# A change to a kernel

A Trainium2 kernel in Tile. Each change is traced through the code before it is run; then its result is given, and at the end why.

## The reference

~~~python
import math
import jax, jax.numpy as jnp
from jax import lax
import numpy as np
D_MODEL = 1024
BATCH = 1
SEQ = 512
DEPTH = 2
HEAD_DIM = 64
ROPE_THETA = 10000.0
BLOCK = 128
NORM_EPS = 1e-6
NEG_INF = -1e30
DA_HEADS = D_MODEL // (2 * HEAD_DIM)
DA_QK = DA_HEADS * 2 * HEAD_DIM
DA_V = DA_HEADS * 2 * HEAD_DIM
WINDOW = 128
SW_HEADS = D_MODEL // HEAD_DIM
SW_KV_HEADS = 4
SW_GROUP = SW_HEADS // SW_KV_HEADS
FFN_HIDDEN = ((8 * D_MODEL // 3 + 255) // 256) * 256
N_A = DEPTH // 2
N_B = DEPTH - N_A
kernel_name = 'yoco_diffattn_swa_sink_hybrid'
def rms_norm(x, g):
    xf = x.astype(jnp.float32)
    y = xf * lax.rsqrt(jnp.mean(xf * xf, axis=-1, keepdims=True) + NORM_EPS)
    return (y * g.astype(jnp.float32)).astype(x.dtype)
def rope_tables(positions):
    inv = 1.0 / (ROPE_THETA ** (jnp.arange(0, HEAD_DIM, 2, dtype=jnp.float32) / HEAD_DIM))
    ang = positions.astype(jnp.float32)[..., None] * inv
    return jnp.cos(ang), jnp.sin(ang)
def apply_rope(x, cos, sin):
    extra = x.ndim - 3
    shp = cos.shape[:2] + (1,) * extra + cos.shape[-1:]
    c = cos.reshape(shp)
    s = sin.reshape(shp)
    x1, x2 = jnp.split(x.astype(jnp.float32), 2, axis=-1)
    return jnp.concatenate([x1 * c - x2 * s, x2 * c + x1 * s], axis=-1).astype(x.dtype)
def swiglu(h, w_gate_up, w_down):
    g, u = jnp.split(h @ w_gate_up, 2, axis=-1)
    return (jax.nn.silu(g) * u) @ w_down
def diff_attention(h, cos, sin, w_qkv, q_norm, k_norm, lam_p, subln, w_o, layer_idx):
    B, S, _ = h.shape
    lambda_init = 0.8 - 0.6 * math.exp(-0.3 * layer_idx)
    q, k, v = jnp.split(h @ w_qkv, [DA_QK, 2 * DA_QK], axis=-1)
    q = apply_rope(rms_norm(q.reshape(B, S, DA_HEADS, 2, HEAD_DIM), q_norm), cos, sin)
    k = apply_rope(rms_norm(k.reshape(B, S, DA_HEADS, 2, HEAD_DIM), k_norm), cos, sin)
    v = v.reshape(B, S, DA_HEADS, 2 * HEAD_DIM)
    lp = lam_p.astype(jnp.float32)
    lam = jnp.exp(jnp.sum(lp[0] * lp[1])) - jnp.exp(jnp.sum(lp[2] * lp[3])) + lambda_init
    scale = 1.0 / math.sqrt(HEAD_DIM)
    nb = S // BLOCK
    qb = jnp.moveaxis(q.reshape(B, nb, BLOCK, DA_HEADS, 2, HEAD_DIM), 1, 0)
    kpos = jnp.arange(S)
    def one_block(args):
        qblk, i = args
        s = jnp.einsum('bqhcd,bkhcd->bhcqk', qblk, k).astype(jnp.float32) * scale
        qpos = i * BLOCK + jnp.arange(BLOCK)
        causal = kpos[None, :] <= qpos[:, None]
        p = jax.nn.softmax(jnp.where(causal, s, NEG_INF), axis=-1)
        a = p[:, :, 0] - lam * p[:, :, 1]
        return jnp.einsum('bhqk,bkhe->bqhe', a.astype(v.dtype), v)
    o = lax.map(one_block, (qb, jnp.arange(nb)))
    o = jnp.moveaxis(o, 0, 1).reshape(B, S, DA_HEADS, 2 * HEAD_DIM)
    o = rms_norm(o, subln) * (1.0 - lambda_init)
    return o.reshape(B, S, DA_V) @ w_o
def shared_kv(x, cos, sin, kv_norm, w_kv, k_norm):
    B, S, _ = x.shape
    k, v = jnp.split(rms_norm(x, kv_norm) @ w_kv, 2, axis=-1)
    k = apply_rope(rms_norm(k.reshape(B, S, SW_KV_HEADS, HEAD_DIM), k_norm), cos, sin)
    v = v.reshape(B, S, SW_KV_HEADS, HEAD_DIM)
    nb = S // WINDOW
    def band(t):
        tp = jnp.pad(t, ((0, 0), (WINDOW, 0), (0, 0), (0, 0))).reshape(B, nb + 1, WINDOW, SW_KV_HEADS, HEAD_DIM)
        return jnp.concatenate([tp[:, :-1], tp[:, 1:]], axis=2)
    return band(k), band(v)
def swa_sink_attention(h, cos, sin, w_q, q_norm, sinks, w_o, kw, vw):
    B, S, _ = h.shape
    nb = S // WINDOW
    q = (h @ w_q).reshape(B, S, SW_KV_HEADS, SW_GROUP, HEAD_DIM)
    q = apply_rope(rms_norm(q, q_norm), cos, sin)
    qb = q.reshape(B, nb, WINDOW, SW_KV_HEADS, SW_GROUP, HEAD_DIM)
    s = jnp.einsum('bnqhgd,bnkhd->bnhgqk', qb, kw).astype(jnp.float32) * (1.0 / math.sqrt(HEAD_DIM))
    qi = jnp.arange(WINDOW)[:, None]
    kj = jnp.arange(2 * WINDOW)[None, :]
    in_band = (kj > qi) & (kj <= qi + WINDOW)
    valid = in_band[None] & ((jnp.arange(nb)[:, None, None] > 0) | (kj >= WINDOW)[None])
    s = jnp.where(valid[None, :, None, None], s, NEG_INF)
    sink = sinks.astype(jnp.float32).reshape(SW_KV_HEADS, SW_GROUP)[None, None, :, :, None, None]
    m = jnp.maximum(jnp.max(s, axis=-1, keepdims=True), sink)
    e = jnp.exp(s - m)
    p = e / (jnp.sum(e, axis=-1, keepdims=True) + jnp.exp(sink - m))
    o = jnp.einsum('bnhgqk,bnkhd->bnqhgd', p.astype(vw.dtype), vw)
    return o.reshape(B, S, SW_HEADS * HEAD_DIM) @ w_o
def setup_inputs(seed: int = 0) -> dict:
    key = jax.random.key(seed)
    ks = jax.random.split(key, 24)
    f32 = jnp.float32
    def w(k, shape, fan_in):
        return jax.random.normal(k, shape, f32) * (fan_in ** -0.5)
    def gain(k, shape):
        return 1.0 + 0.02 * jax.random.normal(k, shape, f32)
    x = jax.random.normal(ks[0], (BATCH, SEQ, D_MODEL), f32)
    offset = jax.random.randint(ks[1], (BATCH, 1), 0, 4096, dtype=jnp.int32)
    positions = jnp.arange(SEQ, dtype=jnp.int32)[None, :] + offset
    return {
        'x': x,
        'positions': positions,
        'attn_norm': gain(ks[2], (DEPTH, D_MODEL)),
        'ffn_norm': gain(ks[3], (DEPTH, D_MODEL)),
        'w_gate_up': w(ks[4], (DEPTH, D_MODEL, 2 * FFN_HIDDEN), D_MODEL),
        'w_down': w(ks[5], (DEPTH, FFN_HIDDEN, D_MODEL), FFN_HIDDEN),
        'da_w_qkv': w(ks[6], (N_A, D_MODEL, 2 * DA_QK + DA_V), D_MODEL),
        'da_q_norm': gain(ks[7], (N_A, 2, HEAD_DIM)),
        'da_k_norm': gain(ks[8], (N_A, 2, HEAD_DIM)),
        'da_lambda': 0.1 * jax.random.normal(ks[9], (N_A, 4, HEAD_DIM), f32),
        'da_subln': gain(ks[10], (N_A, 2 * HEAD_DIM)),
        'da_w_o': w(ks[11], (N_A, DA_V, D_MODEL), DA_V),
        'kv_norm': gain(ks[12], (D_MODEL,)),
        'w_kv': w(ks[13], (D_MODEL, 2 * SW_KV_HEADS * HEAD_DIM), D_MODEL),
        'k_norm': gain(ks[14], (HEAD_DIM,)),
        'sw_w_q': w(ks[15], (N_B, D_MODEL, SW_HEADS * HEAD_DIM), D_MODEL),
        'sw_q_norm': gain(ks[16], (N_B, HEAD_DIM)),
        'sw_sinks': 0.5 * jax.random.normal(ks[17], (N_B, SW_HEADS), f32),
        'sw_w_o': w(ks[18], (N_B, SW_HEADS * HEAD_DIM, D_MODEL), SW_HEADS * HEAD_DIM),
    }
def reference(x, positions, attn_norm, ffn_norm, w_gate_up, w_down, da_w_qkv, da_q_norm, da_k_norm,
              da_lambda, da_subln, da_w_o, kv_norm, w_kv, k_norm, sw_w_q, sw_q_norm, sw_sinks, sw_w_o):
    cos, sin = rope_tables(positions)
    kw = vw = None
    for l in range(DEPTH):
        h = rms_norm(x, attn_norm[l])
        if l < N_A:
            x = x + diff_attention(h, cos, sin, da_w_qkv[l], da_q_norm[l], da_k_norm[l],
                                   da_lambda[l], da_subln[l], da_w_o[l], l)
        else:
            if l == N_A:
                kw, vw = shared_kv(x, cos, sin, kv_norm, w_kv, k_norm)
                h = rms_norm(x, attn_norm[l])
            j = l - N_A
            x = x + swa_sink_attention(h, cos, sin, sw_w_q[j], sw_q_norm[j], sw_sinks[j], sw_w_o[j], kw, vw)
        x = x + swiglu(rms_norm(x, ffn_norm[l]), w_gate_up[l], w_down[l])
    return x
_drawn_inputs = setup_inputs
def setup_inputs(seed=0):
    import zlib
    import numpy as np
    out = dict(_drawn_inputs(seed))
    spreads = {}
    factors = {'ffn_norm': 3.415,
     'da_q_norm': 3.642,
     'da_k_norm': 3.502,
     'da_lambda': 3.51,
     'da_subln': 3.241,
     'kv_norm': 8.0,
     'k_norm': 8.0,
     'sw_q_norm': 8.0,
     'sw_sinks': 56.484}
    for name, (base, spread) in spreads.items():
        noise = np.random.default_rng([zlib.crc32(name.encode()), seed]).standard_normal(out[name].shape)
        drawn = base * np.exp(spread * noise) if base else spread * noise
        out[name] = __import__('jax').numpy.asarray(drawn.astype(out[name].dtype))
    for name, factor in factors.items():
        out[name] = (out[name] * factor).astype(out[name].dtype)
    return out
~~~

## The kernel

This version passes the check below. Parts that the changes do not touch are left out, as marked.

~~~python
import math
from contextlib import ExitStack
import concourse.bass as bass
import concourse.tile as tile
from concourse import mybir
from concourse.masks import make_identity
from concourse._compat import with_exitstack
F32 = mybir.dt.float32
F32R = mybir.dt.float32r
I32 = mybir.dt.int32
AF = mybir.ActivationFunctionType
ALU = mybir.AluOpType
AX = mybir.AxisListType
PSUM = bass.MemoryType.PSUM
P = 128
S = 512
NT = S // P
D = 1024
KT = D // P
HD = 64
FFN = 2816
NQ = FFN // 256
EPS = 1e-6
# ... lines 24 to 66 stand in the diff
        (41.8, U, 3, 0),
# ... lines 68 to 112 stand in the diff
def two_pi_parts():
    rest, parts = 2.0 * math.pi, []
    for _ in range(5):
        e = math.floor(math.log2(rest))
        step = 2.0 ** (e - 7)
        part = math.floor(rest / step) * step
        parts.append(part)
        rest -= part
    parts.append(rest)
    return parts
# ... lines 123 to 147 left out
):
    nc = tc.nc
    count = [0]
    def nm(s):
        count[0] += 1
        return f"{s}_{count[0]}"
    cp = ctx.enter_context(tc.tile_pool(name="cp", bufs=1))
    xp = ctx.enter_context(tc.tile_pool(name="xp", bufs=1))
    wp = ctx.enter_context(tc.tile_pool(name="wp", bufs=1))
# ... lines 157 to 160 left out
    pri = {"boost": BOOST, "evac": EVAC}
    def acc():
        return ps.tile([P, 512], F32, name=nm("acc"), tag="acc", bufs=4)
    def att(tag="tr"):
        return ps.tile([P, 512], F32, name=nm(tag), tag=tag, bufs=3 if tag == "tr" else 1)
    def small(shape, tag, bufs=2, dt=F32):
        return sp.tile(shape, dt, name=nm(tag), tag=tag, bufs=bufs)
# ... lines 168 to 196 left out
        with tc.high_priority(offset=2 * HOT):
# ... lines 198 to 223 left out
    def parts(unit, raw, h, gains=None, by_cols=False):
        a, b = raw.shape[1:]
        part = raw[:, :, h * b // 2:(h + 1) * b // 2] if by_cols else raw[:, h * a // 2:(h + 1) * a // 2, :]
        hi = wp.tile(list(part.shape), F32R, name=nm("hi"), tag="hi", bufs=HLB)
        lo = wp.tile(list(part.shape), F32R, name=nm("lo"), tag="lo", bufs=HLB)
# ... lines 229 to 240 left out
        with tc.high_priority(offset=pri["boost"]):
# ... lines 242 to 249 left out
        nc.tensor.matmul(dst, sh, mh, start=start, stop=False)
        nc.tensor.matmul(dst, sh, ml, start=False, stop=False)
        nc.tensor.matmul(dst, sl, mh, start=False, stop=stop)
    def split_evac(hi, lo, src):
        with tc.high_priority(offset=pri["evac"]):
            nc.scalar.copy(hi, src)
            nc.vector.tensor_tensor(lo, src, hi.bitcast(F32), op=ALU.subtract)
    def new_hT():
        hh = xp.tile([P, KT, S], F32R, name=nm("hTh"), tag="hTh", bufs=1)
        hl = xp.tile([P, KT, S], F32R, name=nm("hTl"), tag="hTl", bufs=1)
        return hh, hl
    def transpose_in(hT, src, t, h):
        pt = att()
# ... lines 263 to 267 left out
    def gemm(units_fn, hT, width, per_unit, post, hook=None):
        units = units_fn()
        pts = [acc() for _ in range(NT)]
# ... lines 271 to 303 left out
        for _ in gen:
# ... lines 305 to 316 left out
        ts = []
# ... lines 318 to 323 left out
    def head_stats(ap, ts, groups):
# ... lines 325 to 333 left out
        scl = small([P, 32], "hscl", bufs=2)[:, 0:n]
# ... lines 335 to 338 left out
    def rope(ap, t, groups, turns, stretch, nk, kscl, twice=True):
        w = groups * HD
        u = ap.tile([P, 512], F32, name=nm("u"), tag="u", bufs=3)[:, 0:w]
        td = ap.tile([P, 512], F32, name=nm("td"), tag="td", bufs=TDB)[:, 0:w]
# ... lines 343 to 345 left out
        out, src, by = stretch(td)
        nc.vector.tensor_tensor(out, src, by, op=ALU.mult)
        nc.vector.tensor_tensor(td, td, u, op=ALU.add)
        q, k = td[:, 0:w - nk * HD], td[:, w - nk * HD:w]
        if nk and not twice:
            k3 = k.rearrange("p (g e) -> p g e", e=HD)
            nc.vector.tensor_tensor(k3, k3, kscl.unsqueeze(2).to_broadcast([P, nk, HD]), op=ALU.mult)
            return td
        if nk:
            kd = ap.tile([P, 512], F32, name=nm("kd"), tag="kd", bufs=1)
            k2 = kd.rearrange("p (g a e) -> p g a e", a=2, e=HD)
            nc.vector.tensor_tensor(k2[:, :, 0, :], k.rearrange("p (g e) -> p g e", e=HD),
                                    kscl.unsqueeze(2).to_broadcast([P, nk, HD]), op=ALU.mult)
            nc.scalar.copy(k2[:, :, 1, :], k2[:, :, 0, :])
            k = kd
        return q, k
    def turn_cols(z, n):
        pt = att()
        for g in range(n):
# ... lines 365 to 379 stand in the diff
        src = pt.rearrange("p (g q) -> p g q", q=P)
        hi, lo = (z[:, :, t * P:(t + 1) * P] for z in kT)
        with tc.high_priority(offset=pri["evac"]):
            nc.scalar.copy(hi, src)
            nc.vector.tensor_tensor(lo, src, hi.bitcast(F32), op=ALU.subtract)
# ... lines 385 to 388 left out
    def o_block(units, pieces, t, ready=None):
        while ready and not ready():
            yield None
        for n in range(2):
            pt = acc()
# ... lines 394 to 400 left out
    class Flow:
# ... lines 402 to 405 left out
        def prep(self, ring, fn, after=-1):
            order = self.rings[ring]
            held = order[-self.size[ring]] if len(order) >= self.size[ring] else None
            order.append(len(self.preps))
            self.preps.append((fn, held, after))
            self.last.append(None)
            return ring, len(order) - 1
        def step(self, fn, *uses):
            for ring, k in uses:
                self.last[self.rings[ring][k]] = len(self.steps)
            self.steps.append((fn, uses))
            return len(self.steps) - 1
# ... lines 418 to 431 left out
    class Ffn:
# ... lines 433 to 443 left out
        def norm(self, t):
            if self.hT is None:
                self.hT = new_hT()
            with tc.high_priority(offset=HOT):
# ... lines 448 to 453 left out
                for h in range(2):
                    hs = slice(h * 512, (h + 1) * 512)
# ... lines 456 to 464 left out
        def up_tile(self, pt, unit, col, c0, c1):
            hT = self.hT
            for k in range(KT):
                hi, lo = unit[k // 4].halves[col]
                mm3(pt[:, c0:c1], hi[:, k % 4, :], lo[:, k % 4, :],
                    hT[0][:, k, c0:c1], hT[1][:, k, c0:c1], k == 0, k == KT - 1)
        def gate(self, dst, pg, pu):
            with tc.high_priority(offset=HOT):
                nc.scalar.activation(dst, pg, AF.Silu)
                nc.vector.tensor_tensor(dst, dst, pu, op=ALU.mult)
        def new_lf(self, q):
            self.lf[q] = self.fp.tile([P, 7, 256], F32, name=nm("lf"), tag="lf", bufs=3)
            return self.lf[q]
        def left(self, q):
            z = self.lf[q]
            tt = nc.vector.tensor_tensor
            tt(z[:, 4, :], z[:, 1, :], z[:, 3, :], op=ALU.add)
            tt(z[:, 5, :], z[:, 4, :], z[:, 0, :], op=ALU.subtract)
# ... lines 483 to 503 stand in the diff
            pts = self.pts = [acc() for _ in range(4)]
            for c0 in (0, 256):
                for m in range(4):
                    if c0 == 0 and m in lead:
                        lead[m]()
# ... lines 509 to 546 stand in the diff
                            self.load_g(q)
                return go
            def part(m, c, j):
                def go():
                    if j == 0:
                        banks.append(acc())
                    hi, lo = parts[m, c, j]
                    for k in range(4):
                        z = 4 * j + k
                        mm3(banks[-1], hi[:, k, :], lo[:, k, :], self.hT[0][:, z, :], self.hT[1][:, z, :],
                            z == 0, z == KT - 1)
                    if c and j:
                        lf = self.new_lf(q) if m == 0 else self.lf[q]
                        self.gate(lf[:, 2 * m:2 * m + 2].rearrange("p a q -> p (a q)"), *banks[-2:])
                        if m:
                            self.left(q)
                return go
# ... lines 564 to 568 left out
        def up7(self, flow, q):
            parts, st, bank = {}, {}, {}
            tt = nc.vector.tensor_tensor
            def sums12():
                r0, r1 = self.rs[q, 0], self.rs[q, 1]
                for n in range(2):
                    st[n] = wp.tile([P, 2, 4, P], F32, name=nm("raw"), tag="raw", bufs=RAWB)
                tt(st[0], r0[:, :, :, P:256], r1[:, :, :, P:256], op=ALU.add)
                tt(st[1], st[0], r0[:, :, :, 0:P], op=ALU.subtract)
            def source(f, c):
                if f in ("s1", "s2", "s4"):
                    return st[f == "s2"][:, c]
                return self.rs[q, f in ("12", "22")][:, c, :, P:256] if f in ("s3", "22") else \
# ... lines 582 to 588 stand in the diff
                    if (f, c) == ("s1", 1):
                        tt(r0[:, :, :, P:256], r0[:, :, :, 0:P], r0[:, :, :, P:256], op=ALU.subtract)
                    if (f, c) == ("s2", 1):
                        tt(st[0], r1[:, :, :, 0:P], st[1], op=ALU.subtract)
                    if (f, c) == ("s3", 1):
                        self.load_r(q + 1, 1)
                    if (f, c) == ("22", 1):
                        self.load_r(q + 2, 0)
                        self.load_g(q)
                return go
            def product(f, c, b, n, fresh):
                def go():
                    if fresh:
                        bank[b, c] = acc() if b == "X" else att("po") if (b, c) == ("Z", 1) else att()
                    hi, lo = parts[f, c]
                    bh, bl = self.block(n)
                    dst = bank[b, c][:, 0:256]
# ... lines 606 to 614 left out
                    with tc.high_priority(offset=HOT):
# ... lines 616 to 631 left out
                        if f == "s4":
                            d = uc[:, 1, :] if c else lf[:, 1, :]
                            tt(d, d, y, op=ALU.add)
                            if c:
                                tt(lf[:, 1:4:2, :], lf[:, 1:4:2, :], uc[:, 1:3, :], op=ALU.mult)
                            else:
                                nc.scalar.activation(lf[:, 1:4:2, :], lf[:, 1:4:2, :], AF.Silu)
                        if f == "22":
                            if c:
                                tt(lf[:, 2, :], lf[:, 2, :], x, op=ALU.mult)
                            else:
                                nc.scalar.activation(lf[:, 2, :], x, AF.Silu)
                    if (f, c) == ("22", 1):
                        self.left(q)
                return go
# ... lines 647 to 653 stand in the diff
            banks, rights, lefts = {}, {}, {}
            tt = nc.vector.tensor_tensor
# ... lines 656 to 668 stand in the diff
                    src = self.lf[q][:, (0, 2, 5, 4, 1, 6, 3)[s], :]
                    ah = self.fp.tile([P, 256], F32R, name=nm("ah"), tag="ah", bufs=AHB)
                    al = self.fp.tile([P, 256], F32R, name=nm("al"), tag="al", bufs=AHB)
                    nc.scalar.copy(ah, src)
                    tt(al, src, ah.bitcast(F32), op=ALU.subtract)
                    lefts[s, q] = ah, al
                return go
            def part(s, b, t, i, fresh, post):
                def go():
                    if fresh and i == 0:
                        if last:
                            banks[b, t] = att() if b == "Z" else acc()
                        else:
                            banks[b, t] = acc() if b == "Y" else att("po") if (b, t) == ("Z", 1) else att()
                    if i == 0 and hook.get(s) and t in hook[s]:
                        hook[s][t]()
                    bank, tk = banks[b, t], slice(t * P, (t + 1) * P)
                    (ah, al), (hi, lo) = lefts[s, qs[i]], rights[s, qs[i]]
                    for n, (l, r) in enumerate(((ah, hi), (ah, lo), (al, hi))):
                        nc.tensor.matmul(bank, l[:, tk], r, start=fresh and i == 0 and n == 0,
                                         stop=i == len(qs) - 1 and n == 2, skip_group_check=not fresh)
                    if i < len(qs) - 1:
                        return
                    for a, n, end in post:
                        tok = 2 * a + t
                        pieces = 2 if last == "out" and end and tok == 3 else 1
                        w = 512 // pieces
                        for c0 in range(0, 512, w):
                            cs = slice(n * 512 + c0, n * 512 + c0 + w)
                            with tc.high_priority(offset=HOT):
                                if last or not XDB:
                                    tt(xs[:, tok, cs], xs[:, tok, cs], bank[:, c0:c0 + w], op=ALU.add)
                                else:
                                    xd = self.fp.tile([P, 512], F32, name=nm("xd"), tag="xd", bufs=XDB)
                                    nc.scalar.copy(xd, bank)
                                    nc.gpsimd.dma_start(out=xs[:, tok, cs], in_=xd, accum_op=ALU.add)
# ... lines 705 to 710 stand in the diff
                ("X", False, ((0, 0, False),)),
                ("Y", True, ((1, 0, False),)),
                ("X", False, ((1, 0, True),)),
# ... lines 714 to 732 stand in the diff
            chunks = [(0, 1), (2, 3, 4), (5, 6, 7), (8, 9, 10)]
            for qs in chunks:
# ... lines 735 to 740 stand in the diff
        def first_pair(self):
            self.load_g(0)
            lf = self.new_lf(0)
            for m in range(2):
                self.gate(lf[:, 2 * m:2 * m + 2].rearrange("p a q -> p (a q)"), self.pts[2 * m], self.pts[2 * m + 1])
            self.left(0)
    hT = new_hT()
    def first_turn(k):
        if k >= KT:
            return
        pt = att()
        for t in range(NT):
            nc.tensor.transpose(pt[:, t * P:(t + 1) * P], xs[:, t, k * P:(k + 1) * P], ident)
        gk = gT[:, k:k + 1]
        with tc.high_priority(offset=HOT):
# ... lines 756 to 762 left out
    maskD = cp.tile([P, 512], F32, name="maskD")
# ... lines 764 to 826 left out
    class Pair:
# ... lines 828 to 858 left out
        def rope(self, i):
            if i >= NT:
                return
            t = self.ts[i]
# ... lines 863 to 866 left out
                return [(u[:, j, a], z[:, j, b], s[:, j, b].unsqueeze(1).to_broadcast([P, 2, 2, 32])) for j in range(2)]
            def stretch(td):
                td, z = (y.rearrange("p (j h e) -> p j h e", j=2, h=2) for y in (td, t))
                return td, z, Cd[:, i].unsqueeze(2).to_broadcast([P, 2, 2, P])
            self.td[i] = rope(self.ap, t, 8, turns, stretch, 4, self.scl[:, i, 4:8], False)
# ... lines 872 to 896 stand in the diff
            mx, sm, sb = self.mx, self.sm, self.sb[i]
            nc.vector.scalar_tensor_tensor(mx, mx, -1.0, self.scl[:, i, 0:4], op0=ALU.mult, op1=ALU.mult)
            for h in range(2):
                for c in range(2):
                    g = 2 * h + c
                    nc.scalar.activation(sb[h][:, c, 0:n], sb[h][:, c, 0:n], AF.Exp, bias=mx[:, g:g + 1],
                                         scale=self.scl[:, i, g:g + 1], accum_out=sm[:, g:g + 1])
            rs = small([P, 2], "rs2")
            nc.vector.reciprocal(rs, sm[:, 1::2])
            cl = small([P, 2], "cl")
            nc.vector.scalar_tensor_tensor(cl, rs, nlam, sm[:, 0::2], op0=ALU.mult, op1=ALU.mult)
            for h in range(2):
                p0, p1 = sb[h][:, 0, 0:n], sb[h][:, 1, 0:n]
# ... lines 910 to 915 left out
        def turn(self, i, h):
# ... lines 917 to 920 left out
            th, tl = self.aT[hf, h]
            pt = att()
            src = self.sb[i][h]
# ... lines 924 to 930 left out
        def weigh(self, hf, h):
# ... lines 932 to 934 left out
            th, tl = self.aT[hf, h]
# ... lines 936 to 972 left out
    with tc.tile_pool(name="da", bufs=1, reuse_waits="tile") as ap:
# ... lines 974 to 1028 left out
        def o_da(half, ts, ready=None):
# ... lines 1030 to 1034 left out
        at = [0]
        for p in range(4):
            pr = pairs[p]
            todo = sorted(late + [(z[0], 1) + z[1:] for z in pr.steps()], key=lambda z: z[:2])
            if p < 3:
# ... lines 1040 to 1042 left out
                todo = [z for z in todo if z[0] < 48]
# ... lines 1044 to 1059 left out
        for n, _ in enumerate(o_da(1, (3,))):
# ... lines 1061 to 1064 left out
    with tc.tile_pool(name="ffn0", bufs=1, reuse_waits="tile") as fp:
# ... lines 1066 to 1074 left out
            lead(1)()
        ffn.rest(fp, {6: {0: lead(2), 1: lead(3)}, "end": tail}, lambda t, ns: None)
    hT = nxt[0]
    pri.update(boost=SW_BOOST, evac=SW_EVAC)
    with tc.tile_pool(name="sw", bufs=1, reuse_waits="tile") as ap:
        gq = [gT[:, 8 + k:9 + k] for k in range(KT)]
# ... lines 1081 to 1092 stand in the diff
            nc.gpsimd.dma_start(out=gsw[:, 1, :], in_=k_norm.partition_broadcast(P))
            nc.gpsimd.affine_select(out=maskS[:, 0:P], in_=maskS[:, 0:P], pattern=[[1, P]],
                                    compare_op=ALU.is_gt, fill=NEG, base=0, channel_multiplier=-1)
            for e in range(2):
                nc.gpsimd.memset(vpad[e][:, :, 0::2, :].bitcast(F32), 0.0)
            tables(Cs, Ss, gsw, HD, nc.gpsimd, nc.gpsimd)
        def units_of(wv, c0, width, gains):
            step = 1024 // width
            def go():
                return [load_w([wv[:, k:k + step, c0:c0 + width]], step, width, gains[k:k + step]) for k in range(0, KT, step)]
            return go
        def heads(z):
            return z.rearrange("p (g e) -> p g e", e=HD)
# ... lines 1106 to 1113 left out
        def sw_rope(t, i, j, groups, kscl):
            C = Cs[:, i, j, :].unsqueeze(1).to_broadcast([P, groups, HD])
# ... lines 1116 to 1119 left out
        def k_post(pts):
            tk = []
            for t in range(NT):
                tt = ap.tile([P, 256], F32, name=nm("tk"), tag="tk", bufs=4)
# ... lines 1124 to 1126 left out
            ks = head_stats(ap, tk, 4)
            for t in range(NT):
                td["k", t] = sw_rope(tk[t], t, 1, 4, ks[:, t, :])[1]
        def v_post(pts):
            for t in range(NT):
                src = heads(pts[t][:, 0:256])
                dh = vpad[0][:, t, 1::2, :]
                with tc.high_priority(offset=HOT):
                    nc.scalar.activation(dh, src, AF.Copy, scale=rx[:, t:t + 1])
                    nc.vector.scalar_tensor_tensor(vpad[1][:, t, 1::2, :], src, rx[:, t:t + 1], dh.bitcast(F32),
                                                   op0=ALU.mult, op1=ALU.subtract)
            vdone.add(0)
        def place(u):
            ch, r = divmod(u, 8)
            i, kk = divmod(r, 2)
            return ch, i, kk, 2 * ch + kk, ((i - 1, i) if i else (0,))
# ... lines 1143 to 1173 stand in the diff
            nc.vector.scalar_tensor_tensor(mx, mx, -1.0, qscl, op0=ALU.mult, op1=ALU.mult)
            nc.vector.scalar_tensor_tensor(mx, sk, -1.0, mx, op0=ALU.mult, op1=ALU.min)
            es = small([P, 4], "es")
            nc.vector.tensor_tensor(es, sk, mx, op=ALU.add)
            for g in range(4):
                nc.scalar.activation(sb[:, g, 0:n], sb[:, g, 0:n], AF.Exp, bias=mx[:, g:g + 1], scale=qscl[:, g:g + 1],
                                     accum_out=sm[:, g:g + 1])
            nc.scalar.activation(es, es, AF.Exp)
            nc.vector.tensor_tensor(sm, sm, es, op=ALU.add)
            rs = small([P, 4], "rs")
            nc.vector.reciprocal(rs, sm)
            for g in range(4):
                nc.scalar.activation(sb[:, g, 0:n], sb[:, g, 0:n], AF.Copy, scale=rs[:, g:g + 1])
            soft[u] = sb
        pT, soft, kdone, vdone = {}, {}, set(), set()
        def turn_p(u, b):
            ch, i, kk, kv, blocks = place(u)
            if b >= len(blocks):
                return
            pt = att()
# ... lines 1194 to 1200 left out
        def weigh(u):
            ch, i, kk, kv, blocks = place(u)
# ... lines 1203 to 1227 left out
        def hook(k, t):
# ... lines 1229 to 1235 left out
            if k == 2:
                transpose_in(hT, xs[:, 1, :], 1, 1)
                transpose_in(hT, xs[:, 2, :], 2, 1)
            if k == 3:
                transpose_in(hT, xs[:, 3, :], 3, 1)
        run(gemm(units_of(wkv, 0, 256, gkv), hT, 256, 4, k_post, hook))
        def turn_k(t):
            k_evac(kT, t, turn_cols(td["k", t], 4))
            kdone.add(t)
        def hook(k, j):
            if j:
                return
            for t, at in enumerate(SW_K):
                if at == k:
                    turn_k(t)
# ... lines 1251 to 1258 stand in the diff
                     gemm(units_of(wqv, 512, 512, gq), hT, 512, 2, q_post(1))]
                    + [o_sw(0, t) for t in range(NT)] + [o_sw(1, t) for t in range(NT - 1)])
        now = 0.0
        for at, *z in sorted(todo, key=lambda z: z[0]):
            fill.pull(at - now)
            now = at
# ... lines 1265 to 1273 left out
        for n, _ in enumerate(o_sw(1, 3)):
# ... lines 1275 to 1279 left out
    with tc.tile_pool(name="ffn1", bufs=1, reuse_waits="tile") as fp:
# ... lines 1281 to 1290 left out
def kernel(**inputs):
# ... lines 1292 to 1298 left out
    for name in _INS + ['inv_freq']:
        a = _np.ascontiguousarray(inputs[name] if name in inputs else _inv_freq())
        arrays[f"in_{name}_dram"] = a
        args.append(nc.dram_tensor(f"in_{name}_dram", a.shape, _mybir.dt.from_np(a.dtype), kind="ExternalInput").ap())
    for i, (shape, dtype) in enumerate(_OUTS):
        dt = _mybir.dt.from_np(_np.dtype(dtype))
        args.append(nc.dram_tensor(f"out_{i}_dram", shape, dt, kind="ExternalOutput").ap())
# ... lines 1306 to 1309 left out
~~~

## The check

Each version is built for the chip and then run in the instruction-level simulator with its race detector on. The run must end, and the outputs must be finite and agree with the reference within bounds. A version can fail by a data race, a semaphore race, a deadlock, NaN or inf, wrong values, a read of memory that it has not written, or a refusal by the build. The simulator fills memory that was never written with NaN and refuses most reads of bytes that still belong to an earlier tile. Tile gives a tile its slot at its first write; tiles of one tag take their slots in the order in which the code first writes them, while other ready work may be reordered; a deadlock over slots is found when the kernel is built. The race detector takes semaphore waits and drains, with what follows from them, as order. Queue order serves between TensorE's matmuls and transposes, except in the row-tile case below; on another engine it does not order a compute instruction's write after an earlier compute instruction's read, whatever the distance. It also counts as data races, when nothing orders them, two engines on one PSUM bank and 32-partition quadrant, reads included; two matmuls from different row tiles of one tiling mode into one bank and quadrant; and two Pool instructions in which different Q7 cores both read or both write the same 16 partitions, the cores being counted from each operand's start partition. A wait on an engine's compute instruction covers its earlier compute instructions. Most reads of SBUF or PSUM bytes last written under another tensor's name are refused, padding included.

## Change 1, to the kernel above

~~~diff
--- before.py
+++ after.py
@@ -24,43 +24,46 @@
 NEG = -1e30
 SCALE = 0.125
 LAM0 = 0.8 - 0.6 * math.exp(-0.3 * 0)
-FAST = (2, 3, 5, 6, 8, 9)
-AHEAD = {'w': 4, 'a': 4}
-AHB = 5
+FAST = (2, 3, 4, 5, 6, 7, 8, 9, 10)
+AHEAD = {'w': 6, 'a': 5}
+AHB = 6
 WRAW = 3
 XDB = 0
-BOOST = 42
+DLO = (1, 4, 5)
+LATE = 5
+GS = 5
+NTH = 4
+FIRST = lambda nc: nc.sync
+BOOST = 18
 HOT = 1220
-EVAC = 17
+EVAC = 3
 RAWB = 2
 HLB = 8
 TDB = 2
 QB = 3
 AFTER_A = 2
 AFTER_V = 2
-NPRI = 759
-DA_FILL = 0.65
+NPRI = 184
+DA_FILL = 0.6339
 def DA_STEPS(T, C, U, W, N, B):
     return [
-        (0, T, 0),
-        (5, C, 0, 0),
+        (1.3, T, 0),
         (5.4, T, 1),
-        (5.78, C, 0, 1),
-        (7.16, C, 1, 0),
-        (11, C, 1, 1),
+        (6.4, C, 0, (0, 1)),
+        (9.7, C, 1, (0, 1)),
         (11.9, T, 2),
         (13.5, U, 0, 1),
-        (17.5, U, 0, 0),
-        (17.8, C, 2, 0),
+        (16, U, 0, 0),
+        (17.8, C, 2, (0,)),
         (19, T, 3),
-        (20.59, U, 1, 0),
-        (20.84, C, 2, 1),
-        (22.01, W, 0, 0),
+        (20.6, U, 1, 0),
+        (20.8, C, 2, (1,)),
+        (22, W, 0, 0),
         (23.1, U, 1, 1),
-        (24.5, C, 3, 0),
+        (24.5, C, 3, (0,)),
         (28.5, W, 0, 1),
         (30.5, N, 0),
-        (31.9, C, 3, 1),
+        (31.9, C, 3, (1,)),
         (32.5, U, 2, 0),
         (38.3, B, 0),
         (38.8, U, 2, 1),
@@ -68,45 +71,43 @@
         (42.8, U, 3, 1),
         (43, W, 1, 0),
         (43.1, W, 1, 1),
-        (47.84, N, 1),
-        (58.9, B, 1),
+        (47.8, N, 1),
+        (59.2, B, 1),
     ]
 def DA_STEPS3(T, C, U, W, N, B):
     return [
         (0, T, 0),
-        (3, C, 0, 0),
+        (3, C, 0, (0, 1)),
         (5, T, 1),
-        (6, C, 0, 1),
-        (10, C, 1, 0),
-        (12.5, C, 1, 1),
+        (9.1, C, 1, (0, 1)),
         (13, T, 2),
         (13.5, U, 0, 0),
         (15, U, 0, 1),
-        (16.2, C, 2, 0),
+        (16.2, C, 2, (0,)),
         (19, T, 3),
-        (20.3, C, 2, 1),
+        (19.7, U, 1, 0),
         (22.4, U, 1, 1),
-        (23.5, U, 1, 0),
-        (25, C, 3, 0),
+        (24.4, C, 2, (1,)),
+        (25.2, C, 3, (0,)),
         (26.3, W, 0, 0),
         (27.3, W, 0, 1),
         (30.9, N, 0),
-        (31.4, C, 3, 1),
+        (31.4, C, 3, (1,)),
         (35.8, U, 2, 1),
-        (36.16, B, 0),
+        (36.2, B, 0),
         (37.1, U, 2, 0),
         (39.4, U, 3, 0),
         (40.8, U, 3, 1),
         (42.8, W, 1, 0),
-        (43.34, W, 1, 1),
-        (48.57, N, 1),
-        (56.87, B, 1),
+        (43.3, W, 1, 1),
+        (48.6, N, 1),
+        (56.9, B, 1),
     ]
 DA_FILL3 = 0.4757
 SW_K = [4, 5, 6, 12]
-SW_AT = [5.2, 7.3, 8.7, 15.1, 16, 17.8, 8.8, 10.9, 12.3, 18.7, 19.6, 21.3, 10.1, 13.3, 14.8, 21.1, 22, 23.7, 14.7, 16.8, 18.3, 24.6, 25.5, 27.73, 16.7, 19.5, 20.9, 27.3, 28.2, 29.9, 21.66, 23.76, 25.16, 31.56, 32.46, 34.96, 26.5, 28.6, 30, 36.4, 37.3, 39, 31.1, 33.2, 34.6, 41, 41.9, 43.6, 37.3, 39.4, 40.8, 45.7, 48.1, 49.8, 39, 41.1, 42.5, 48.24, 49.8, 51.5, 43.1, 45.2, 46.6, 53.13, 53.9, 55.6, 45.6, 47.7, 49.1, 56.3, 56.83, 58.1, 49.9, 52, 53.4, 60.6, 61.36, 61.69, 52.53, 55.4, 56.8, 64, 64.1, 65.09, 57.5, 59.6, 61, 67.86, 68.3, 70.39, 61.5, 63.6, 65, 72.2, 72.3, 74.39]
-SW_R = [-0.4, 13.7, 14.24, 39.07, 43.47, 47.06]
-SW_F = 37.2
+SW_AT = [3.6, 8, 13.5, 14.4, 16.2, 6.5, 10, 16.4, 17.3, 19, 7.8, 12.2, 18.8, 19.7, 21.4, 12.4, 16, 22.3, 22.3, 25.4, 16.1, 20, 26.7, 27.6, 29.3, 21.1, 24.3, 31, 31.9, 34.4, 26.5, 29.7, 36.4, 36.4, 39, 31.1, 34.3, 41, 41, 43.6, 37.3, 40.8, 44.7, 46.3, 49.8, 39, 42.5, 47.2, 48, 51.5, 43.1, 46.6, 52.1, 53.9, 55.6, 43.7, 49.7, 55.3, 56.8, 58.1, 49.9, 53.4, 59.6, 60.2, 61.7, 50.9, 55.2, 62.2, 62.5, 63.4, 55.9, 59.4, 65.2, 66.7, 68.7, 58.4, 63.4, 69.5, 70.7, 72.7]
+SW_R = [-0.4, 13.7, 16.5, 39.1, 43.5, 47.1]
+SW_F = 34
 SW_BOOST = 43
 SW_EVAC = 50
 OSW = 8
@@ -365,15 +366,14 @@
             nc.tensor.transpose(pt[:, g * P:(g + 1) * P], z[:, g * P:(g + 1) * P], ident)
         return pt
     def q_evac(ap, pt):
-        q = ap.tile([P, 512], F32R, name=nm("q"), tag="q", bufs=QB)
-        src = pt[:, 0:256].rearrange("p (s q) -> p s q", q=P)
-        dst = q.rearrange("p (s j q) -> p s j q", j=2, q=P)
-        a, b = slice(0, HD), slice(HD, P)
-        with tc.high_priority(offset=pri["evac"]):
-            for j, (own, other) in enumerate(((a, b), (b, a))):
-                nc.scalar.copy(dst[own, :, j], src[own])
-                nc.vector.tensor_tensor(dst[other, :, j], src[own], dst[own, :, j].bitcast(F32), op=ALU.subtract)
+        q = [ap.tile([P, 256], F32R, name=nm("q"), tag=f"q{z}", bufs=QB) for z in "hl"]
+        split_evac(*q, pt[:, 0:256])
         return q
+    def half_rows(banks, cols, q, k):
+        for a, b in ((0, 0), (0, 1), (1, 0)):
+            for c in range(2):
+                rows = slice(c * HD, (c + 1) * HD)
+                nc.tensor.matmul(banks[c][:, cols], q[a][rows], k[b][rows], start=a + b == 0, stop=a == 1)
     def new_kT(ap, tag):
         return [ap.tile([P, 4, S], F32R, name=nm(tag), tag=f"{tag}{z}") for z in "hl"]
     def k_evac(kT, t, pt):
@@ -483,21 +483,25 @@
             tt(z[:, 1, :], z[:, 0, :], z[:, 1, :], op=ALU.subtract)
             tt(z[:, 6, :], z[:, 2, :], z[:, 5, :], op=ALU.subtract)
         def load_g(self, q):
-            g = self.gs[q] = self.fp.tile([P, 5, 512], F32, name=nm("g"), tag="g", bufs=3)
+            g = self.gs[q] = self.fp.tile([P, GS, 512], F32, name=nm("g"), tag="g", bufs=3)
             for r in range(2):
                 w = self.wd[:, 2 * q + r, :]
                 nc.sync.dma_start(out=g[:, r, :], in_=w[:, 512:1024])
                 nc.sync.dma_start(out=g[:, 2 + r, :], in_=w[:, 0:512])
-        def load_r(self, q, j):
+        def load_r(self, q, j, queue=nc.sync):
             if q < NQ:
                 r = self.rs[q, j] = self.fp.tile([P, 2, 4, 256], F32, name=nm("r"), tag="r", bufs=WRAW)
                 for c in range(2):
-                    nc.sync.dma_start(out=r[:, c], in_=self.wu[:, 4 * j:4 * j + 4, c * FFN + q * 256:c * FFN + (q + 1) * 256])
-        def split(self, src, shape):
+                    queue.dma_start(out=r[:, c], in_=self.wu[:, 4 * j:4 * j + 4, c * FFN + q * 256:c * FFN + (q + 1) * 256])
+        def split(self, src, shape, move=False):
             hi = wp.tile(shape, F32R, name=nm("hi"), tag="hi", bufs=HLB)
             lo = wp.tile(shape, F32R, name=nm("lo"), tag="lo", bufs=HLB)
+            if move:
+                nc.scalar.activation(lo, src, AF.Copy, scale=-1.0)
+                nc.gpsimd.dma_start(out=lo.bitcast(F32), in_=src, accum_op=ALU.add)
             nc.scalar.copy(hi, src)
-            nc.vector.tensor_tensor(lo, src, hi.bitcast(F32), op=ALU.subtract)
+            if not move:
+                nc.vector.tensor_tensor(lo, src, hi.bitcast(F32), op=ALU.subtract)
             return hi, lo
         def start(self, lead):
             gu = self.load_up(0)
@@ -509,38 +513,43 @@
                     self.up_tile(pts[m], gu[m % 2], m // 2, c0, c0 + 256)
         def tokens(self):
             fp, (hh, hl) = self.fp, self.hT
-            self.th, self.tl = (fp.tile([P, 4, 4, 256], F32R, name=nm(z), tag=z) for z in ("th", "tl"))
-            ra, rb = (fp.tile([P, 10, 256], F32, name=nm("g"), tag="g", bufs=3) for _ in range(2))
+            ra, rb = (fp.tile([P, 2 * GS, 256], F32, name=nm("g"), tag="g", bufs=3) for _ in range(2))
             b11, b12, b21, b22 = ra[:, 0:4], ra[:, 4:8], rb[:, 0:4], rb[:, 4:8]
             tt = nc.vector.tensor_tensor
             def whole(dst, k, t):
                 sl = (slice(None), slice(k, k + 4), slice(t, t + 256))
                 tt(dst, hh[sl].bitcast(F32), hl[sl].bitcast(F32), op=ALU.add)
             def put(n, src):
-                nc.scalar.copy(self.th[:, n], src)
-                tt(self.tl[:, n], src, self.th[:, n].bitcast(F32), op=ALU.subtract)
-            whole(b11, 0, 0)
-            whole(b12, 0, 256)
-            whole(b22, 4, 256)
-            whole(b21, 4, 0)
-            tt(b22, b22, b12, op=ALU.subtract)
-            tt(b12, b12, b11, op=ALU.subtract)
-            tt(b11, b22, b11, op=ALU.add)
-            put(0, b12)
-            put(1, b11)
-            tt(b21, b21, b11, op=ALU.subtract)
-            put(2, b22)
-            put(3, b21)
+                h, l = self.block(n)
+                nc.scalar.copy(h, src)
+                tt(l, src, h.bitcast(F32), op=ALU.subtract)
+            def sums():
+                tt(b22, b22, b12, op=ALU.subtract)
+                tt(b12, b12, b11, op=ALU.subtract)
+            def sums2():
+                tt(b11, b22, b11, op=ALU.add)
+                tt(b21, b21, b11, op=ALU.subtract)
+            self.later = lambda: put(6, b22)
+            yield whole(b11, 0, 0), whole(b12, 0, 256)
+            yield whole(b22, 4, 256), whole(b21, 4, 0)
+            yield sums()
+            yield put(3, b12), sums2()
+            yield put(4, b11)
+            yield put(5, b21)
+            if NTH == 4:
+                yield self.later()
         def block(self, n):
             if n < 3:
                 k, t = ((0, 0), (4, 0), (4, 256))[n]
                 return [z[:, k:k + 4, t:t + 256] for z in self.hT]
+            if n - 3 == NTH:
+                return [z[:, 0:4, 256:512] for z in self.hT]
             return self.th[:, n - 3], self.tl[:, n - 3]
         def up(self, flow, q):
             parts, banks = {}, []
             def make(m, c, j):
                 def go():
-                    parts[m, c, j] = self.split(self.rs[q, j][:, c, :, m * P:(m + 1) * P], [P, 4, P])
+                    parts[m, c, j] = self.split(self.rs[q, j][:, c, :, m * P:(m + 1) * P], [P, 4, P], (m, c, j) in DLO)
                     if m and c:
                         self.load_r(q + 1 + j, 1 - j)
                         if j:
@@ -582,7 +591,7 @@
                     self.rs[q, f == "12"][:, c, :, 0:P]
             def make(f, c):
                 def go():
-                    parts[f, c] = self.split(source(f, c), [P, 4, P])
+                    parts[f, c] = self.split(source(f, c), [P, 4, P], (f, c) in DLO)
                     r0, r1 = self.rs[q, 0], self.rs[q, 1]
                     if (f, c) == ("11", 1):
                         sums12()
@@ -647,7 +656,7 @@
             for f, c in (("11", 0), ("11", 1), ("s1", 0), ("s1", 1), ("s2", 0), ("s2", 1), ("12", 0), ("s3", 0),
                          ("s3", 1), ("12", 1), ("s4", 0), ("s4", 1), ("22", 0), ("22", 1)):
                 b, n, fresh = {"11": ("X", 0, True), "s1": ("Y", 3, True), "s2": ("X", 4, False), "12": ("Z", 1, True),
-                               "s3": ("X", 5, False), "s4": ("Y", 2, False), "22": ("X", 6, False)}[f]
+                               "s3": ("X", 6, False), "s4": ("Y", 2, False), "22": ("X", 5, False)}[f]
                 last = flow.step(product(f, c, b, n, fresh), flow.prep("w", make(f, c)))
             self.ready[q] = last
         def down(self, flow, qs, last, hook, done):
@@ -656,13 +665,16 @@
             def make_right(s, q):
                 def go():
                     g = self.gs[q]
-                    rights[s, q] = [z[:, 0, :] for z in self.split(g[:, (0, 1, 4, 0, 2, 3, 1)[s]:][:, 0:1, :], [P, 1, 512])]
-                    if s == 0:
-                        tt(g[:, 0, :], g[:, 2, :], g[:, 0, :], op=ALU.subtract)
-                        tt(g[:, 4, :], g[:, 3, :], g[:, 0, :], op=ALU.subtract)
+                    two = GS - 1 if GS == 6 else 0
+                    if s == 2:
+                        tt(g[:, two, :], g[:, 3, :], g[:, 4, :], op=ALU.subtract)
+                    src = (0, 1, two, 4, 2, 3, two)[s]
+                    rights[s, q] = [z[:, 0, :] for z in self.split(g[:, src:src + 1, :], [P, 1, 512], s in DLO)]
+                    if s == 1:
+                        tt(g[:, 4, :], g[:, 2, :], g[:, 0, :], op=ALU.subtract)
                         tt(g[:, 2, :], g[:, 3, :], g[:, 2, :], op=ALU.subtract)
-                    if s == 1:
-                        tt(g[:, 1, :], g[:, 1, :], g[:, 4, :], op=ALU.subtract)
+                    if s == 2:
+                        tt(g[:, two, :], g[:, 1, :], g[:, two, :], op=ALU.subtract)
                 return go
             def make_left(s, q):
                 def go():
@@ -705,6 +717,7 @@
                             if end and last:
                                 done(tok, cs)
                 return go
+            todo = []
             for s, (b, fresh, post) in enumerate((
                 ("X", True, ((0, 1, False),)),
                 ("Z", True, ((0, 1, True),)),
@@ -714,19 +727,27 @@
                 ("Y", False, ((0, 0, True),)),
                 ("X", False, ((1, 1, True),)),
             )):
-                uses = [(flow.prep("w", make_right(s, q)), flow.prep("a", make_left(s, q), self.ready[q])) for q in qs]
+                todo.append((s, b, fresh, post))
+            heads, n = LATE, len(qs) - 1
+            order = [(z, i) for z in todo[:heads] for i in range(n)] + [(z, n) for z in todo[:heads]] +                 [(z, i) for z in todo[heads:] for i in range(n + 1)]
+            for (s, b, fresh, post), i in order:
+                q = qs[i]
+                uses = flow.prep("w", make_right(s, q)), flow.prep("a", make_left(s, q), self.ready[q])
                 for t in range(2):
-                    for i in range(len(qs)):
-                        flow.step(part(s, b, t, i, fresh, post), *uses[i])
+                    flow.step(part(s, b, t, i, fresh, post), *uses)
             if "end" in hook:
                 flow.step(hook["end"])
         def rest(self, fp, hook, done, out=False):
             self.fp = fp
             self.lf, self.gs, self.rs, self.ready = {}, {}, {}, {0: -1}
+            self.th, self.tl = (fp.tile([P, NTH, 4, 256], F32R, name=nm(z), tag=z) for z in ("th", "tl"))
+            for z in ("ah", "al"):
+                fp.tile([P, 256], F32R, name=nm(z), tag=z, bufs=AHB)
             for q, j in ((1, 0), (1, 1), (2, 0)):
-                self.load_r(q, j)
+                self.load_r(q, j, FIRST(nc))
             if FAST:
-                self.tokens()
+                for _ in self.tokens():
+                    pass
             flow = Flow({"w": HLB, "a": AHB})
             flow.step(lambda: self.first_pair())
             self.ready[0] = 0
@@ -735,6 +756,8 @@
                 for q in qs:
                     if q:
                         (self.up7 if q in FAST else self.up)(flow, q)
+                        if q == 1 and NTH == 3:
+                            flow.step(lambda: self.later())
                 end = qs is chunks[-1]
                 self.down(flow, qs, end and ("out" if out else "mid"), hook if end else {}, done)
             flow.run()
@@ -872,25 +895,24 @@
         def flip(self, i):
             k_evac(self.qkT, i, turn_cols(self.td[i], 4))
             self.rope(i + 1)
-        def score(self, i, h):
+        def score(self, i, hs):
             n = (i + 1) * P
-            if h == 0:
+            if hs[0] == 0:
                 self.mx = small([P, 4], "mx")
                 self.sm = small([P, 4], "sm")
                 self.sb[i] = [self.ap.tile([P, 2, 512], F32, name=nm("s"), tag="s", bufs=4) for _ in range(2)]
             pts = [att() for _ in range(2)]
             tk = slice(i * P, (i + 1) * P)
-            for a, b in ((0, 0), (0, 1), (1, 0)):
+            cols = [slice(x * 256, x * 256 + n) for x in range(len(hs))]
+            for x, h in enumerate(hs):
+                half_rows(pts, cols[x], [z[:, h, tk] for z in self.qkT], [z[:, 2 + h, 0:n] for z in self.qkT])
+            for x, h in enumerate(hs):
                 for c in range(2):
-                    rows = slice(c * HD, (c + 1) * HD)
-                    nc.tensor.matmul(pts[c][:, 0:n], self.qkT[a][rows, h, tk], self.qkT[b][rows, 2 + h, 0:n],
-                                     start=a + b == 0, stop=a == 1)
-            for c in range(2):
-                with tc.high_priority(offset=pri["evac"]):
-                    nc.vector.tensor_tensor_reduce(
-                        out=self.sb[i][h][:, c, 0:n], in0=pts[c][:, 0:n], in1=maskD[:, 512 - n:512], scale=1.0,
-                        scalar=-3e38, op0=ALU.add, op1=ALU.max, accum_out=self.mx[:, 2 * h + c:2 * h + c + 1])
-            if h == 1:
+                    with tc.high_priority(offset=pri["evac"]):
+                        nc.vector.tensor_tensor_reduce(
+                            out=self.sb[i][h][:, c, 0:n], in0=pts[c][:, cols[x]], in1=maskD[:, 512 - n:512], scale=1.0,
+                            scalar=-3e38, op0=ALU.add, op1=ALU.max, accum_out=self.mx[:, 2 * h + c:2 * h + c + 1])
+            if hs[-1] == 1:
                 self.soften(i)
         def soften(self, i):
             n = (i + 1) * P
@@ -1081,12 +1103,14 @@
         gkv = [gT[:, 16 + k:17 + k] for k in range(KT)]
         Cs = ap.tile([P, NT, 2, HD], F32, name="Cs")
         Ss = ap.tile([P, NT, 2, HD], F32, name="Ss")
+        ap.tile([P, D], F32, name="s", tag="s", bufs=4)
+        ap.tile([P, 512], F32, name="t", tag="t", bufs=4)
         maskS = maskD[:, 256:512]
         vpad = [ap.tile([P, NT, 9, HD], F32R, name=nm("vpad"), tag=f"vpad{e}") for e in range(2)]
         kT = new_kT(ap, "kTs")
         wqv = sw_w_q[0].rearrange("(k p) n -> p k n", p=P)
         wkv = w_kv.rearrange("(k p) n -> p k n", p=P)
-        ts, scl, td, qs, sbs, o_all = {}, {}, {}, {}, {}, {}
+        ts, scl, td, qs, o_all = {}, {}, {}, {}, {}
         def prepare():
             gsw = ap.tile([P, 2, HD], F32, name="gsw", tag="tk", bufs=4)
             nc.gpsimd.dma_start(out=gsw[:, 0, :], in_=sw_q_norm[0].partition_broadcast(P))
@@ -1143,31 +1167,23 @@
         def turn_q(u):
             ch, i, kk, kv, blocks = place(u)
             qs[u] = q_evac(ap, turn_cols(td[ch, i][:, kk * 256:(kk + 1) * 256], 2))
-        def score(u, pr):
+        def score(u):
             ch, i, kk, kv, blocks = place(u)
             assert kdone.issuperset(blocks)
             n = len(blocks) * P
-            if pr == 0:
-                sbs[u] = ap.tile([P, 4, 256], F32, name=nm("s"), tag="s", bufs=4), small([P, 4], "mx")
-            sb, mx = sbs[u]
-            q = qs[u]
-            pt = att()
-            for e in range(2):
-                g = 2 * pr + e
-                cs = slice(e * 256, e * 256 + n)
-                gsl = slice(g * P, (g + 1) * P)
-                ks = slice(blocks[0] * P, blocks[0] * P + n)
-                nc.tensor.matmul(pt[:, cs], q[:, gsl], kT[0][:, kv, ks], start=True, stop=False)
-                nc.tensor.matmul(pt[:, cs], q[:, gsl], kT[1][:, kv, ks], start=False, stop=True)
-            for e in range(2):
-                g = 2 * pr + e
-                cs = slice(e * 256, e * 256 + n)
-                with tc.high_priority(offset=pri["evac"]):
-                    nc.vector.tensor_tensor_reduce(
-                        out=sb[:, g, 0:n], in0=pt[:, cs], in1=maskS[:, 256 - n:256], scale=1.0, scalar=-3e38,
-                        op0=ALU.add, op1=ALU.max, accum_out=mx[:, g:g + 1])
-            if pr == 0:
-                return
+            sb, mx = ap.tile([P, 4, 256], F32, name=nm("s"), tag="s", bufs=4), small([P, 4], "mx")
+            pts = [att() for _ in range(2)]
+            ks = slice(blocks[0] * P, blocks[0] * P + n)
+            cols = [slice(s * 256, s * 256 + n) for s in range(2)]
+            for s in range(2):
+                half_rows(pts, cols[s], [z[:, s * P:(s + 1) * P] for z in qs[u]], [z[:, kv, ks] for z in kT])
+            for s in range(2):
+                for c in range(2):
+                    g = 2 * s + c
+                    with tc.high_priority(offset=pri["evac"]):
+                        nc.vector.tensor_tensor_reduce(
+                            out=sb[:, g, 0:n], in0=pts[c][:, cols[s]], in1=maskS[:, 256 - n:256], scale=1.0, scalar=-3e38,
+                            op0=ALU.add, op1=ALU.max, accum_out=mx[:, g:g + 1])
             sm = small([P, 4], "sm")
             sk = sinkb[:, 4 * kv:4 * kv + 4]
             qscl = scl[ch][:, i, 4 * kk:4 * kk + 4]
@@ -1251,8 +1267,8 @@
         run(gemm(units_of(wqv, 0, 512, gq), hT, 512, 2, q_post(0), hook))
         todo = [(k - 8, t, turn_k) for t, k in enumerate(SW_K) if k >= 8]
         for u in range(16):
-            for n, f in enumerate((turn_q, score, score, turn_p, turn_p, weigh)):
-                todo.append((SW_AT[6 * u + n], u, f) + ((n - 1,) if n in (1, 2) else (n - 3,) if n in (3, 4) else ()))
+            for n, f in enumerate((turn_q, score, turn_p, turn_p, weigh)):
+                todo.append((SW_AT[5 * u + n], u, f) + ((n - 2,) if n in (2, 3) else ()))
         todo += [(at, *z, q_rope) for at, z in zip(SW_R, ((0, 1), (0, 2), (0, 3), (1, 1), (1, 2), (1, 3)))]
         todo.append((SW_F, Ffn))
         fill = Fill([gemm(units_of(wkv, 256, 256, gkv), hT, 256, 4, v_post),
~~~

### Trace

1. Hunks in the diff's order.
 - Constants: `FAST` gains 4, 7, 10; `AHB` 5 to 6; new `DLO`, `LATE = 5`, `GS = 5`, `NTH = 4`, `FIRST`; new priorities and step tables, with C taking a tuple of heads.
 - `q_evac`: tag "q" [P,512] becomes "qh"/"ql" [P,256]; `half_rows` is new.
 - `load_g`, `load_r`, `split`: tile width GS, a queue argument, a `move` form with an accumulating DMA.
 - `tokens`, `block`: th/tl move to `rest`, blocks are renumbered.
 - `up`, `up7`: `DLO` tests, and the s3 and 22 block numbers are swapped.
 - `down`: `make_right` is rewritten for the g slots; the steps are reordered with `LATE`.
 - `rest`: tiles made early, `later` hook.
 - `Pair.score`: two heads share two banks. SW: "s"/"t" tiles made early, one `score` per unit, five times per unit in `SW_AT`.

2. `q_evac`. Does head order survive? The old `dst` was (s j q), so g = 2s + j, with `src[own]` on rows of half j. The new `score` has g = 2s + c, and `rows = slice(c * HD, (c + 1) * HD)` picks the same half. The other operand `kT[:, kv]` must hold k on both halves: `rope` writes `k2[:, :, 0, :]` and copies it to `k2[:, :, 1, :]`, so it does. Three products hi·hi, hi·lo, lo·hi, start at a+b==0 and stop at a==1. Space is 3 × 2 × 1 KiB against 3 × 2 KiB, equal.

3. Row tiles in `half_rows`. Could rows 0-63 and 64-127 meet in one bank? c=0 always writes `banks[0]` and c=1 `banks[1]`, two `att()` tiles, each a 2 KiB bank. The second head starts at column 256 of the same bank under the same row tile; its start clears bits of a group that is already complete, and the PSUM page says that data stay. For DA i=1, n=256, columns are 0:256 and 256:512; for i=2 and 3 only one head is passed, n=384 and 512. All fit.

4. `Pair.score` tuples: (0,1) allocates mx and softens in one call; (0,) allocates, (1,) softens. The C entries in both tables follow that, and `U` entries of block i come after the last C of i (13.5 after 6.4; 19.7 after 9.1). How `steps()` unpacks them is left out.

5. SW timetable. q_rope must precede turn_q: i=1 at -0.4 against 7.8 (u=2), i=2 at 13.7 against 16.1 (u=4), i=3 at 16.5 against 26.5 (u=6), then 39.1/43.1, 43.5/49.9, 47.1/55.9. "qh" slots: turn_q of u=3 at 12.4 follows score of u=0 at 8. Block 3 of k is turned at 4, before u=6. `(n - 2,)` gives turn_p b = 0 and 1.

6. `split(..., move)`. When is it taken? `(m, c, j) in DLO` and `(f, c) in DLO` compare tuples with ints, so they are false. `s in DLO` is true for s = 1, 4, 5. Then lo is written as -src in F32R, which is -hi, and the DMA adds src, giving src - hi. The DMA is issued from GpSimd, the only engine where the Trainium skill's DMA page allows accumulation, and both sides are F32 after the bitcast, so no cast. Each element is named once. The accumulate reads lo after the activation through Tile's dependence, and later writes of g follow its read by the same tracking. Whether a builder check objects to an F32 write read as F32R cannot be seen here; vpad's memset through a bitcast is read the same way.

7. `tokens`. Do the blocks keep their meaning? Call the quarters B11, B12, B21, B22. `sums`: b22 = B22-B12, b12 = B12-B11. `put(3, b12)`; `sums2`: b11 = B22-B12+B11, b21 = B21-b11. Blocks are 3: B12-B11, 4: b11, 5: b21, 6: b22. Formerly 5 was b22 and 6 was b21; `"s3": ("X", 6, ...)` and `"22": ("X", 5, ...)` swap with them. With NTH=4, `n - 3 == NTH` is never met, and `yield self.later()` writes block 6 inside the loop. th/tl are created in `rest` before `tokens`. Consistent.

8. `make_right` with GS=5, so two=0. g0=W12, g1=W22, g2=W11, g3=W21.
 - s0 takes W12.
 - s1 takes W22, then g4 = W11-W12, g2 = W21-W11.
 - s2 sets g0 = g3-g4 = W21-W11+W12, takes it, then g0 = W22-g0.
 - s3 takes g4, s4 g2, s5 g3, s6 g0.
 These equal the old seven operands. The new order keeps s rising for every q, so the in-place updates hold.

9. The order in `down`. Which partial sums does bank X hold when it is posted? The list is X(0,1), Z(0,1), X(0,0), Y(1,0), X(1,0), Y(0,0), X(1,1). X is a running sum: s0 is posted to (0,1), s0+s2 to (0,0), s0+s2+s4 to (1,0), all to (1,1). This needs s0 finished for every q before any s2 matmul enters X.
 The new order is `[(z, i) for z in todo[:heads] for i in range(n)] + [(z, n) for z in todo[:heads]]`, then the rest, with `heads, n = LATE, len(qs) - 1`, so heads = 5.

10. First chunk, qs = (0, 1), n = 1, by hand for t = 0:
 - s0 q0: `fresh and i == 0`, X allocated, X = s0q0.
 - s1 q0 into Z.
 - s2 q0: not fresh, the same `banks["X", 0]`, start False, so X = s0q0 + s2q0.
 - s3 q0 into Y.
 - s4 q0: X = s0q0 + s2q0 + s4q0.
 - s0 q1, i = n: X gains s0q1, and the post adds X to `xs[:, tok, cs]` for (a=0, n=1).
 So (0,1) receives s2q0 + s4q0 beyond A11·W12. Is anything later subtracting it? The posts only add; Z's post to (0,1) gives s1 alone. The extra stays.
 At s2 q1, X posted to (0,0) holds s4q0 too early, wrong as well. At s4 q1 X holds the right sum, and (1,0) and (1,1) come out right.

11. Middle and last chunks. For (2,3,4), n=2: s2 and s4 of q=2 and q=3 are in X before s0 of q=4 posts. (8,9,10) repeats it in both FFN layers. The extra terms are full-sized products of activations and weights, not rounding.

12. Could slots deadlock ahead of that? Outside the last chunk X0, X1 and Z0 are live on "tr" (3 slots), Z1 on "po" (1), Y0 and Y1 on "acc" (4). Last chunk: X and Y fill 4 "acc", Z takes 2 "tr". All fit, and the hook's transposes come at s=6 and at its `"end"`, after Z is posted. Ring preps are made in the order in which the steps use them, so "w" with 8 and "a" with 6 advance. g keeps 3 slots, and the preps of a chunk precede the loads of the next.

13. Never-written "ah", "al", "s", "t" tiles take no slot, since a slot comes at first write. The growth of "ah"/"al" is 2 KiB; the total cannot be formed from printed lines.

14. Forecast. The bank X mixing of steps 9 to 11 is certain on every schedule, since it is in TensorE program order. Nothing orders it differently, and no race, NaN or unwritten read goes with it. The unseen builder checks on the DMA-written F32R operand are only possible. The expected end is a clean run whose outputs for the first 256 tokens of each FFN are wrong, with the second layer's attention carrying that further.

Verdict before the run: it gives wrong values (chance of passing: 4 in 100).

### Result

The version gave wrong values.

~~~text
output 0 (1, 512, 1024): relative error 1.045e+00 (under 2e-2 is asked for); farthest at (0, 13, 536): 52.7627067565918 for -33.76451873779297
~~~

## Trying a fix

Steps 9 to 11 found this fault: the wrong value at (0, 13, 536), relative error 1.045e+00, lies in the block posted from X after `s` = 0. `LATE = 5` sets it off. A repair must finish `s` = 0 for every `q` first; `LATE = 2` keeps the late last `q`.

~~~diff
--- before.py
+++ after.py
@@ -31,5 +31,5 @@
 XDB = 0
 DLO = (1, 4, 5)
-LATE = 5
+LATE = 2
 GS = 5
 NTH = 4
~~~

The prefix now holds only `s` = 0 in X and `s` = 1 in Z, two separate banks per `t`, so both finish for all of `qs` before `s` = 2 adds to X. Later entries run whole, one `s` at a time. No tile or space is added, and Y's banks open later than before. The remaining risk is a second wrong value hidden by the first, or a changed wait among slots; the operand algebra of steps 7 and 8 holds. Chance of passing: 91 in 100.

The patched version passed the check.

The run confirms that with `LATE = 2` the sums posted from X agree with the reference; the patched version was not run on a chip. The patch cures the fault. It gives up running `s` = 2, 3 and 4 of the earlier `q` ahead of the last `q`, and keeps that form for `s` = 0 and 1. The other hunks passed only together, so none is proven alone.

## Why change 1 failed

The rule comes from the code's own accumulation and post order: a running sum that is posted at several points may hold, at each post, only the products meant for that post. Before the change `down` kept `s` outermost, so each `s` ended for every `q` before the next began.

A chip would form the same wrong sums: the Trainium skill's PSUM page says that matmuls complete in program order and add where the bits are set.

The trace in hindsight. The forecast was right. Steps 9 and 10 decided it, by running chunk (0, 1) through `order` and reading X at each post, and they hold; step 11 extends them correctly to the longer chunks. Step 4 left the unpacking in `steps()` open, and step 12's word on g slots and ring progress leaned on parts of `Flow` that are left out. Step 6 left open a builder check on the DMA-written F32R operand: the failing version was built and simulated to the end, and the patched version keeps the move form for s = 1, 4 and 5, so the build accepts it. The runs showed no second fault.

To carry over. When a reorder touches products that share a running accumulator posted at several points, list for the shortest chunk what the bank holds at each post, and check that no later product has entered before an earlier post.
